# A change to a kernel

A Trainium2 kernel in raw Bass. Each change is traced through the code before it is run; then its result is given, and at the end why.

## The inputs

From the reference program:

~~~python
D_MODEL = 1024
BATCH = 1
SEQ = 128
DEPTH = 2
DEC_BATCH = 1
DEC_SEQ = 256
PAST_LEN = 128
GRID_W = 64
N_BRANCH = 4
BRANCH_W = D_MODEL // 4
POOL_GROUPS = 4
POOL_GC = BRANCH_W // POOL_GROUPS
POOL_WINDOWS = (2, 4, 8, 16)
DA_HEADS = 4
DA_HD = BRANCH_W // DA_HEADS
DA_D = DA_HD // 2
FT_GROUPS = 4
FT_GC = BRANCH_W // FT_GROUPS
MLA_HEADS = 4
MLA_NOPE = 64
MLA_ROPE = 32
MLA_V = 64
MLA_QK = MLA_NOPE + MLA_ROPE
Q_LORA = 192
KV_LORA = 128
FFN_HIDDEN = 2816
CONV_W = 3
ROPE_BASE = 10000.0
EPS = 1e-6
Q_BLOCK = 128
GATE_COLS = N_BRANCH * D_MODEL
POOL_COLS = BRANCH_W
DA_COLS = 3 * DA_HEADS * DA_HD
FT_COLS = BRANCH_W
MLA_COLS = Q_LORA + KV_LORA + MLA_ROPE
IN_COLS = GATE_COLS + POOL_COLS + DA_COLS + FT_COLS + MLA_COLS
IN_SPLITS = [GATE_COLS, GATE_COLS + POOL_COLS, GATE_COLS + POOL_COLS + DA_COLS,
             GATE_COLS + POOL_COLS + DA_COLS + FT_COLS]
kernel_name = 'hybrid_diffusion_prefix_trunk_step'
~~~

The reference program's inputs, by name, type and shape:

~~~text
x_prompt: float32 [1, 128, 1024]
x_sample: float32 [1, 256, 1024]
c: float32 [1, 1024]
c_ctx: float32 [1024]
cache_diff_k: float32 [1, 2, 128, 4, 64]
cache_diff_v: float32 [1, 2, 128, 4, 64]
cache_mla_ckv: float32 [1, 2, 128, 128]
cache_mla_krope: float32 [1, 2, 128, 32]
w_ada: float32 [2, 1024, 6144]
b_ada: float32 [2, 6144]
g_norm1: float32 [2, 1024]
g_norm2: float32 [2, 1024]
w_in: float32 [2, 1024, 5728]
pool_w: float32 [2, 4, 64, 64]
pool_scale: float32 [2, 256]
diff_qnorm: float32 [2, 32]
diff_knorm: float32 [2, 32]
diff_lambda: float32 [2, 4, 32]
diff_subln: float32 [2, 64]
mla_qa_norm: float32 [2, 192]
w_uq: float32 [2, 192, 384]
mla_kv_norm: float32 [2, 128]
w_ukv: float32 [2, 128, 512]
mla_qnorm: float32 [2, 96]
mla_knorm: float32 [2, 96]
w_branch: float32 [2, 4, 256, 1024]
w_out: float32 [2, 1024, 1024]
w_up: float32 [2, 1024, 5632]
conv_w: float32 [2, 3, 5632]
conv_b: float32 [2, 5632]
w_down: float32 [2, 2816, 1024]
~~~

## The kernel

This version passes the check below. Parts that the changes do not touch are left out, as marked.

~~~python
import math
from contextlib import ExitStack
import concourse.bass as bass
from concourse import mybir
F32 = mybir.dt.float32
F32R = mybir.dt.float32r
ACT = mybir.ActivationFunctionType
ALU = mybir.AluOpType
AX = mybir.AxisListType.X
P = 128
D = 1024
KD = D // P
DEPTH = 2
CTX, LAT, PAST = 128, 256, 128
L0 = CTX
TOK = CTX + LAT
GRID_W = 64
HEADS = 4
HD = 64
DAD = 32
QKW = 96
NOPE, ROPE, VW = 64, 32, 64
QL, KVL = 192, 128
FFN = 2816
FB = FFN // P
EPS = 1e-6
WINDOWS = (2, 4, 8, 16)
UNIT = KD * P
SLOTS = 4
U_MIX, U_GATE, U_BR, U_OUT, U_UP, U_DN = 13, 32, 8, 8, 2 * FB, 3 * KD
G0 = U_MIX
B0 = G0 + U_GATE
O0 = B0 + U_BR
P0 = O0 + U_OUT
D0 = P0 + U_UP
UNITS = D0 + U_DN
SKIP = 7
ADA = 48
HEAD = 16
START_ADA = 6
WARM = 11
CHUNK = (1, 0, 2, 3, 4, 5)
ADA_ORDER = [(0, 0, k) for k in range(KD)] + [(0, 1, k) for k in range(KD)]
for _at, _q in ((0, 4), (0, 5), (1, 3), (1, 5)):
    ADA_ORDER += [(_at, _q, k) for k in range(KD)]
ADA_AT = {unit: c for c, unit in enumerate(ADA_ORDER)}
READ_AT = {pair: n for n, pair in enumerate([(0, 0), (0, 1), (0, 4), (0, 5), (1, 3), (1, 5)])}
RING = HEAD
RING_STEPS = (20, 22)
RING_LOADS = (18, 20, 22)
RING_BRANCHES = ((0, 2), (2, 3))
NORM_ADA = (24, 40)
HOLE_ADA = 32
ROWS = [(0, q, e) for q in (2, 3) for e in range(KD)]
ATTN_BLOCKS = len(ROWS)
ROWS += [(1, q, e) for q in range(3) for e in range(KD)]
MLP_BLOCKS = len(ROWS)
ROWS += [(1, 4, e) for e in range(KD)]
ROWS_DONE = {pair: 2 * ROWS.index((*pair, KD - 1)) + 2 for pair in ((0, 2), (0, 3), (1, 0), (1, 1), (1, 2), (1, 4))}
DOWN_LAST = (2, 2, 1, 1, 1, 1, 1, 1)
HOLE_LOW = 3
ROW_LOADS = (0, 1, 3, 5, 7, 9, 11, 13, 14, 16, 18, 20)
MIX_ROWS = ({10: 2, 11: 2, 12: 2, 13: 1, 14: 1, 15: 2, 16: 1, 17: 2, 18: 1, 19: 1, 20: 1, 21: 1, 22: 1},
            {u: 1 for u in range(5, 21)})
STEP_ROWS = ({0: 1, 1: 1, 2: 1, 3: 1, 13: 2, 14: 2, 15: 2, 16: 2, 17: 2}, {})
BR = (4, 5, 2, 3, 6, 7, 0, 1)
STRIP = 32
PREP_GATES = 8
SCORE_BANK = (2, 3, 6, 7)
SINGLE = (16, 17)
UQ_BANK, UK_BANK = (3, 2, 6, 7), (2, 6, 7, 4)
FOURIER_BANK, POOL_BANK = (5, 2, 6), (3, 7)
STEPS = 24
MIX = ["xa0", "xa1", "q0", "q1", "k0", "k1", "xc0", "xc1", "v0", "v1", "cq", "ckv", "cqr"]
PJ = {n: i for i, n in enumerate(("xa0", "xa1", "xc0", "xc1", "q0", "q1", "k0", "k1", "cq", "ckv", "cqr"))}
SPLIT_ORDER = (0, 1, 4, 5, 2, 3, 6, 7)
SQUARES = 5
BRANCH = [(d, n) for d in range(2) for n in range(3)] + [(0, 3), (1, 3)] + [(d, n) for d in range(2, KD) for n in range(4)]
BRANCH_BANK = [(0, 1, 3, 6, 2, 4, 5)[use % 7] for use in range(len(BRANCH))]
OUT_BANK = (2, 5, 4, 0)
SUM_BANK = (4, 3)
GATED = 4
MERGED_AT = [BRANCH.index((d, 3)) + 1 for d in range(KD)]
HEAD_PARAMS = 8 + 8 + ADA
PCOL, _n = {}, 0
for _name, _w in (("g1", 8), ("g2", 8), ("b_ada", ADA), ("conv_w", 3 * 2 * FB), ("conv_b", 2 * FB),
                  ("pool_scale", 2), ("qn", 1), ("kn", 1), ("subln", 1), ("one_minus_init", 1),
                  ("lam_init", 1), ("lam", 4 * DAD), ("qa_a", 1), ("qa_b", 1), ("kvn", 1),
                  ("mqn", 1), ("mkn", 1), ("w_uq_a", HEADS * QKW), ("w_uq_b", HEADS * QKW),
                  ("w_ukv", HEADS * (NOPE + VW)), ("pool_w", 2 * P)):
    PCOL[_name] = (_n, _n + _w)
    _n += _w
PW = _n
SQUARED = ("q0", "q1", "k0", "k1", "cq", "ckv", "cqr")
CCOL = {n: (i * P, (i + 1) * P) for i, n in enumerate(("ones", "ident", "ones32", "ones64"))}
CCOL["dft"] = (4 * P, 6 * P)
CCOL["cos"] = (6 * P, 8 * P)
CCOL["sin"] = (8 * P, 10 * P)
CCOL["spread"] = (10 * P, 11 * P)
CW = 11 * P
ROTATE = [j ^ 8 for j in range(32)]
TF_C = 2 * TOK
PAD = 8
PADDED = TOK + 3 * PAD
HALF_C, HALF_L = CTX // 2 + 1, LAT // 2 + 1
HALVES = HALF_C + HALF_L
TF_L = TF_C + 2 * HALF_C
TW = TF_L + 2 * 2 * HALF_L
HC = 2 * PAST + HEADS * HD + PAST + PAST
def mod_bank(layer, q):
    return 7, 2 * P * (q % 2)
def score_bank(i, m):
    return SCORE_BANK[2 * (i % 2) + m] if i < 12 else SCORE_BANK[i % 2 if i not in SINGLE else 0]
def half(h):
    return slice(h % 2 * NOPE, h % 2 * NOPE + NOPE)
class Links:
    def __init__(self, eng, sem):
        self.eng, self.sem, self.n = eng, sem, 0
    def __call__(self, ins):
        self.n += 1
        return ins.then_inc(self.sem, 1)
    def wait(self, but=0):
        self.eng.wait_ge(self.sem, self.n - but)
def program(nc, stream, start_w, ada_w, ada_rows, start_ada, params, caches, consts, time_consts, x_in, cond,
            y_out, k_out, v_out, ckv_out, krope_out):
    ctx = ExitStack()
    with ctx:
        def tile(name, width, offset, dt=F32, parts=P):
            offset = -(-offset // 32) * 32
            return nc.alloc_sbuf_tensor_at(name, [parts, width], dt, offset=offset), offset + 4 * width
        def sem(name):
            return ctx.enter_context(nc.semaphore(name))
        def blocks(t, width=TOK):
            return t[:, :].rearrange("p (k t) -> p k t", t=width)
# ... lines 135 to 137 left out
        late_t, _ = tile("gated_late", KD * TOK, o)
# ... lines 139 to 194 left out
        rt_t, rt_end = tile("rope_tmp", 2 * LAT, nc.sbuf_usable_end - 4 * 2 * LAT - 32)
        assert o <= rt_end - 4 * 2 * LAT and rt_end <= nc.sbuf_usable_end, (o, nc.sbuf_usable_end)
        brh_t, o = tile("branch_hi", 6 * TOK, att, F32R)
        brl_t, _ = tile("branch_lo", 8 * TOK, first_at, F32R)
# ... lines 199 to 206 left out
        headb_t, _ = tile("ada_head_b", HOLE_LOW * UNIT, alo_at)
# ... lines 208 to 244 left out
        cond_rows = nc.dram_tensor("cond_rows", (2, P, KD), F32, kind="Internal").ap()
# ... lines 246 to 266 left out
        EPSC, NEGLAM, GSUB = small[:, 0:1], small[:, 1:2], small[:, 2:3]
        def pc(name, a=0, b=None, p0=0, p1=P):
            lo, hi = PCOL[name]
            return par[p0:p1, lo + a:(hi if b is None else lo + b)]
        def cc(name, p0=0, p1=P, a=0, b=None):
            lo, hi = CCOL[name]
            return cn[p0:p1, lo + a:(hi if b is None else lo + b)]
        def strip(g):
            return slice(32 * g, 32 * g + 32)
        def head_sums():
            return cn[:, CCOL["ones32"][0]:CCOL["ones32"][1]:4]
        def head_spread(g):
            return cn[strip(g), CCOL["spread"][0]:CCOL["spread"][1]]
        def row_spread(g):
            return cn[strip(g), CCOL["ident"][0] + 32 * g:CCOL["ident"][0] + 32 * g + 1].to_broadcast([32, QKW])
        bank = [ctx.enter_context(nc.psum_tensor(f"bank{i}", [P, 512], F32)) for i in range(8)]
        RANGES = ((0, CTX, 0), (L0, TOK, 1))
        TILES = (0, L0, L0 + P)
# ... lines 285 to 302 left out
        tc_loaded, stored, y_stored = sem("tc_loaded"), sem("stored"), sem("y_stored")
        hi_ready, lo_ready, unit_done, ada_done = sem("hi_ready"), sem("lo_ready"), sem("unit_done"), sem("ada_done")
        act_own, dve_own, pool_own = sem("act_own"), sem("dve_own"), sem("pool_own")
        cond_exp, cond_ready, eps_ready = sem("cond_exp"), sem("cond_ready"), sem("eps_ready")
# ... lines 307 to 332 left out
        FROM = 1
        block = ctx.enter_context(nc.Block())
        @block.sync
        def _(sp):
            def load_ring(n):
                if n < 2:
                    sp.wait_ge(rows_read, 2 * ATTN_BLOCKS)
                else:
                    sp.wait_ge(ada_done, RING + n - 1)
                c = RING + n
                sp.dma_start(ada[n % 2][:, :], ada_w[c - HEAD:c - HEAD + 1, :, :].rearrange("a p n -> (a p) n")).then_inc(ring_loaded[n % 2], 16)
            def load_norm_ada(l, n):
                c = NORM_ADA[l] + n
                sp.dma_start(norm_ada[n][:, :], ada_w[c - HEAD:c - HEAD + 1, :, :].rearrange("a p n -> (a p) n")
                             ).then_inc(norm_ada_loaded[n // 4], 16)
            def load_hole_ada(n):
                c = HOLE_ADA + n
                sp.dma_start(hole[n], ada_w[c - HEAD:c - HEAD + 1, :, :].rearrange("a p n -> (a p) n")
                             ).then_inc(hole_ada_loaded[n // 4], 16)
            def load_rows(b):
                if b < 2:
                    sp.wait_ge(ada_done, HEAD)
                else:
                    sp.wait_ge(rows_read, 2 * (b - 1))
                    if b in (ATTN_BLOCKS, ATTN_BLOCKS + 1):
                        sp.wait_ge(ada_done, RING + KD)
                sp.dma_start(ada[b % 2][:, :], ada_rows[b:b + 1, :, :].rearrange("a p n -> (a p) n")).then_inc(rows_loaded[b % 2], 16)
            row, row_ops = 0, 0
            def load_rows_behind(ops, end):
                nonlocal row, row_ops
                row_ops += ops
                while row < end and 2 * (row - 1) <= row_ops:
                    load_rows(row)
                    row += 1
            def load_spread(out):
                sp.dma_start(out[:, :], cond_rows.rearrange("t p k -> (t p k)").unsqueeze(0).to_broadcast([P, 2 * D])
                             ).then_inc(attn_spread, 16)
# ... lines 370 to 376 left out
            for j in range(KD):
                if j >= START_ADA:
                    sp.wait_ge(ada_done, 2 * (j - START_ADA + 1))
                sp.dma_start(start_ada_buf[j % START_ADA][:, :], start_ada[j:j + 1, :, :].rearrange("a p n -> (a p) n")
                             ).then_inc(start_ada_loaded[j % START_ADA], 16)
                sp.dma_start(start_raw[j][:, :], start_w[j:j + 1, :, :].rearrange("a p n -> (a p) n")
                             ).then_inc(start_w_loaded[j], 16)
            for l in range(DEPTH):
                def load_unit(u, i=0):
                    n = l * UNITS + i * SLOTS + u - SKIP
                    if n >= SLOTS:
                        sp.wait_ge(unit_done, FROM + SKIP + n - SLOTS + 1)
                    sp.dma_start(raw[n % SLOTS][:, :],
                                 stream[n:n + 1, :, :].rearrange("a p n -> (a p) n")
                                 ).then_inc(raw_loaded[n % SLOTS], 16)
                def load_params(c0, c1, done):
                    sp.dma_start(par[:, c0:c1], params[l:l + 1, :, c0:c1].rearrange("a p n -> (a p) n")).then_inc(done, 16)
# ... lines 394 to 423 left out
                for u in range(first_step + SLOTS + STEPS, O0 + SLOTS):
                    load_unit(u)
                    if l == 0 and u == B0 + SLOTS:
                        load_ring(6)
                        load_ring(7)
# ... lines 429 to 440 left out
                for i in range(U_UP // SLOTS):
                    for j in range(SLOTS):
                        load_unit(P0 + SLOTS + j, i)
                    if l < DEPTH - 1 and i >= 1:
                        load_rows_behind(2, MLP_BLOCKS)
                    if l < DEPTH - 1 and i == 1:
                        sp.wait_ge(gate2_ready, l + 1)
                        sp.dma_start(par[:, 0:HEAD_PARAMS], params[l + 1:l + 2, :, 0:HEAD_PARAMS].rearrange("a p n -> (a p) n")
# ... lines 449 to 471 left out
                def sum_squares(n):
                    at = (l * 2 + n - 1) * SQUARES
                    pool.wait_ge(sq_ready, at + 2)
                    own(nc.gpsimd.tensor_tensor(wide[:, 0:2, :], wide[:, 0:2, :], wide[:, 2:4, :], ALU.add))
                    pool.wait_ge(sq_ready, at + 3)
                    own(nc.gpsimd.tensor_tensor(wide[:, 4, :], wide[:, 4, :], wide[:, 5, :], ALU.add))
                    own.wait(1)
                    own(nc.gpsimd.tensor_tensor(wide[:, 0, :], wide[:, 0, :], wide[:, 1, :], ALU.add))
                    own.wait()
                    nc.gpsimd.tensor_tensor(wide[:, 0, :], wide[:, 0, :], wide[:, 4, :], ALU.add).then_inc(sq_summed, 1)
# ... lines 482 to 544 left out
        def _(act):
            def A(out, in_, func, **kw):
                return nc.scalar.activation(out, in_, func, **kw)
            def logs():
                nc.scalar.preload_act_table_set("natural_log_exp_and_others")
            def tanhs():
                nc.scalar.preload_act_table_set("exp_and_others")
# ... lines 552 to 555 left out
            def square(k, n=2):
                A(wide[:, k:k + n, :], x[:, k:k + n, :], ACT.Square).then_inc(sq_ready, 1)
# ... lines 558 to 561 left out
            for l in range(DEPTH):
                def split(u, i=0):
                    n = l * UNITS + i * SLOTS + u - SKIP
                    s = n % SLOTS
                    act.wait_ge(raw_loaded[s], 16 * (n // SLOTS + 1))
                    if n >= SLOTS:
                        act.wait_ge(unit_done, FROM + SKIP + n - SLOTS + 1)
                    A(whi[s][:, :], raw[s][:, :], ACT.Copy).then_inc(hi_ready, 1)
                def rstds(items, after={}):
                    for i in range(len(items) + 1):
                        if i < len(items):
                            out, ss, width, ready, (semaphore, count) = items[i]
                            act.wait_ge(semaphore, count)
                            own(A(out, ss, ACT.Ln, scale=1.0 / width, bias=EPSC[0:out.shape[0]]))
                        if i >= 1:
                            out, ready = items[i - 1][0], items[i - 1][3]
                            own.wait(1 if i < len(items) else 0)
                            A(out, out, ACT.Exp, scale=-0.5).then_inc(ready, 1)
                        if i in after:
                            after[i]()
                def norm(n):
# ... lines 583 to 586 left out
                    A(rsn, rsn, ACT.Exp, scale=-0.5).then_inc(rstd_ready, 1)
                    if n == 0 and l > 0:
                        act.wait_ge(shift_ready, l)
                    for k in range(KD):
                        if n == 0 and l == 0:
                            start_high(k)
                            act.wait_ge(start_shift, k + 1)
# ... lines 594 to 597 left out
                def start_high(j):
                    act.wait_ge(start_w_loaded[j], 16)
                    A(start_hi[j][:, :], start_raw[j][:, :], ACT.Copy).then_inc(start_w_hi, 1)
# ... lines 601 to 626 left out
                def gate(g):
                    u = G0 + g
                    act.wait_ge(unit_done, FROM + l * UNITS + u + 1)
                    if g < PREP_GATES:
                        A(gates[g], bank[u % 2][:, 0:TOK], ACT.Copy).then_inc(gate_ready, 1)
                    else:
                        A(gates[g], bank[u % 2][:, 0:TOK], ACT.Tanh, scale=0.5).then_inc(gate_ready, 1)
# ... lines 634 to 679 left out
                def turn_out(i):
                    act.wait_ge(turned, l * STEPS + i + 1)
                    act.wait_ge(av_done, FROM + l * STEPS // 2 + i // 2)
                    n = P if (i // 4) % 3 == 0 else 3 * P
                    A(pts[i % 2][:, 0:n], bank[4][:, 0:n], ACT.Copy).then_inc(turned_out, 1)
                def split_branch(n):
                    b = SPLIT_ORDER[n]
                    A(branch_hi[b], brs[:, BR[b], :], ACT.Copy).then_inc(br_hi, 1)
                for i in range(STEPS):
# ... lines 689 to 711 left out
                    if i == 16:
# ... lines 713 to 715 left out
                        tanhs()
                    if i == 19 and l == 0:
                        act.wait_ge(rows_read, 2 * ATTN_BLOCKS)
                    gate(PREP_GATES + i)
# ... lines 720 to 770 left out
                for u in range(3, U_DN + 1):
                    if u < U_DN:
                        split(D0 + u)
                    if l < DEPTH - 1 and u in (10, 16, 22):
                        k = 2 * ((u - 9) // 5)
                        act.wait_ge(x2_ready, FROM + l * KD + k + 2)
                        square(k)
                    if l < DEPTH - 1 and u == U_DN:
                        logs()
                        for k in (KD - 2, KD - 1):
# ... lines 781 to 785 left out
        def _(dve):
            V = nc.vector
# ... lines 788 to 801 left out
                V.sem_inc(s, FROM + 1)
            turned_mod = blocks(rt_t, STRIP)
            for h in range(2):
                dve.wait_ge(x_loaded[h], 16)
                xs = x[:, 4 * h + 2:4 * h + 4, :]
                V.tensor_tensor(wide[:, 4 * h + 2:4 * h + 4, :], xs, xs, ALU.mult).then_inc(start_sq_dve, 1)
                dve.wait_ge(start_sq_dve, h + 1)
                dve.wait_ge(start_sq_act, h + 1)
                V.tensor_tensor(wide[:, 4 * h:4 * h + 2, :], wide[:, 4 * h:4 * h + 2, :], wide[:, 4 * h + 2:4 * h + 4, :],
                                ALU.add).then_inc(start_sq_sum, 1)
            own = Links(dve, dve_own)
            row_op = 0
            for l in range(DEPTH):
                def split(u, i=0):
                    n = l * UNITS + i * SLOTS + u - SKIP
                    s = n % SLOTS
                    dve.wait_ge(hi_ready, n + 1)
                    V.tensor_tensor(wlo[s][:, :], raw[s][:, :], whi[s][:, :].bitcast(F32), ALU.subtract).then_inc(lo_ready, 1)
                def low(out, full, high):
                    return V.tensor_tensor(out, full, high.bitcast(F32), ALU.subtract)
                def modulation(at, q):
                    b, c0 = mod_bank(at, q)
                    k0, t0 = 8 * CHUNK[q], LAT if q == 4 else 0
                    dve.wait_ge(ada_done, ADA_AT[at, q, KD - 1] + 1)
                    own.wait()
                    V.transpose(rt_t[:, t0:t0 + KD * STRIP], bank[b][:, c0:c0 + KD * STRIP]).then_inc(mod_read, 1)
                    dve.wait_ge(mod_read, FROM + READ_AT[at, q] + 1)
                    ins = V.tensor_tensor(mod[:, k0:k0 + KD, :], turned_mod[:, t0 // STRIP:t0 // STRIP + KD, 0:2],
                                          pc("b_ada", k0, k0 + KD).unsqueeze(2).to_broadcast([P, KD, 2]), ALU.add)
                    if q == 5:
                        ins.then_inc(gate2_ready, 1)
                    else:
                        own(ins)
                def row_products(n, tile, out):
                    nonlocal row_op
                    for o in range(row_op, row_op + n):
                        b, t = o // 2, o % 2
                        _, q, e = ROWS[b]
                        if t == 0:
                            dve.wait_ge(rows_loaded[b % 2], 16 * (b // 2 + 1))
                        at = 8 * CHUNK[q] + e
                        if o > 0:
                            dve.wait_ge(rows_read, o)
                        V.scalar_tensor_tensor(out[:, :], ada[b % 2][:, :], 1.0, tile[:, t, :], ALU.mult, ALU.mult,
                                               accum_out=mod[:, at, t:t + 1]).then_inc(rows_read, 1)
                    row_op += n
                def split_and_rows(u):
                    split(u)
                    if u in MIX_ROWS[l]:
                        dve.wait_ge(attn_spread, 16 * l + 16)
                        row_products(MIX_ROWS[l][u], spread_mix, prod_mix_t)
                def row_bias(at, q):
                    k0 = 8 * CHUNK[q]
                    dve.wait_ge(rows_read, ROWS_DONE[at, q])
                    bias = bias_t[:, k0:k0 + KD] if at > l else pc("b_ada", k0, k0 + KD)
                    ins = V.tensor_tensor(mod[:, k0:k0 + KD, :], mod[:, k0:k0 + KD, :],
                                          bias.unsqueeze(2).to_broadcast([P, KD, 2]), ALU.add)
                    if (at, q) == (1, 1):
                        ins.then_inc(shift_ready, 1)
                    else:
                        own(ins)
                def scales(out, k0, gain):
                    own.wait()
                    own(V.scalar_tensor_tensor(out, mod[:, k0:k0 + KD, :], 1.0,
                                               pc(gain).unsqueeze(2).to_broadcast([P, KD, 2]), ALU.add, ALU.mult))
                def norm(n):
                    scale, shift = (sc1, mod[:, 0:8, :]) if n == 0 else (sc2, mod[:, 24:32, :])
                    own.wait()
                    dve.wait_ge(rstd_ready, l * 2 + n + 1)
                    for k in range(KD + 1):
                        if k < KD:
                            for a, b, c in RANGES:
                                ins = V.scalar_tensor_tensor(wide[:, k, a:b], x[:, k, a:b], scale[:, k, c:c + 1],
                                                             rsn[:, a:b], ALU.mult, ALU.mult)
                            ins.then_inc(norm_full, 1)
                        if k == 1 and n == 0 and l > 0:
                            dve.wait_ge(ada_done, HOLE_ADA + HOLE_LOW)
                        if k >= 1:
                            dve.wait_ge(norm_hi, (l * 2 + n) * KD + k)
                            for a, b, c in RANGES:
                                ins = V.scalar_tensor_tensor(alo[:, k - 1, a:b], wide[:, k - 1, a:b], shift[:, k - 1, c:c + 1],
                                                             ahi[:, k - 1, a:b].bitcast(F32), ALU.add, ALU.subtract)
                            ins.then_inc(norm_lo, 1)
                def start_low(j):
                    dve.wait_ge(start_w_hi, j + 1)
                    V.tensor_tensor(start_lo[j][:, :], start_raw[j][:, :], start_hi[j][:, :].bitcast(F32), ALU.subtract
                                    ).then_inc(start_w_lo, 1)
                def start_norm(j):
                    c0 = j * 2 * STRIP
                    turned_block = rt_t[:, c0:c0 + 2 * STRIP].rearrange("p (b c) -> p b c", c=STRIP)
                    dve.wait_ge(ada_done, 2 * (j + 1))
                    turn = V.transpose(rt_t[:, c0:c0 + 2 * STRIP], bank[7][:, c0:c0 + 2 * STRIP])
                    if j < KD - 1:
                        turn.then_inc(start_read, 1)
                        dve.wait_ge(start_read, j + 1)
                    else:
                        turn.then_inc(mod_read, 2)
                        dve.wait_ge(mod_read, FROM + 2)
                    V.tensor_tensor(mod[:, j:2 * KD:KD, :], turned_block[:, :, 0:2],
                                    pc("b_ada", 0, 2 * KD)[:, j:2 * KD:KD].unsqueeze(2).to_broadcast([P, 2, 2]), ALU.add
                                    ).then_inc(start_shift, 1)
                    dve.wait_ge(start_shift, j + 1)
                    own(V.scalar_tensor_tensor(sc1[:, j:j + 1, :], mod[:, KD + j:KD + j + 1, :], 1.0,
                                               pc("g1", j, j + 1).unsqueeze(2).to_broadcast([P, 1, 2]), ALU.add, ALU.mult))
                    own.wait()
                    dve.wait_ge(rstd_ready, 1)
                    for a, b, c in RANGES:
                        ins = V.scalar_tensor_tensor(wide[:, j, a:b], x[:, j, a:b], sc1[:, j, c:c + 1], rsn[:, a:b],
                                                     ALU.mult, ALU.mult)
                    ins.then_inc(norm_full, 1)
                    start_low(j)
                    dve.wait_ge(norm_hi, j + 1)
                    for a, b, c in RANGES:
                        ins = V.scalar_tensor_tensor(alo[:, j, a:b], wide[:, j, a:b], mod[:, j, c:c + 1],
                                                     ahi[:, j, a:b].bitcast(F32), ALU.add, ALU.subtract)
                    ins.then_inc(norm_lo, 1)
                if l == 0:
                    dve.wait_ge(head_par_loaded, 16)
                    for j in range(KD):
                        start_norm(j)
                    for u in range(SKIP, SKIP + 3):
                        split(u)
                else:
                    dve.wait_ge(shift_ready, l)
                    norm(0)
                    modulation(l, 3)
                def lambdas():
                    lam = pc("lam").rearrange("p (a b d) -> p a b d", a=2, b=2)
                    lp = lamp_t[:, :].rearrange("p (a d) -> p a d", a=2)
                    dve.wait_ge(par_loaded, 32 * l + 32)
                    own(V.tensor_tensor(lp, lam[:, :, 0, :], lam[:, :, 1, :], ALU.mult))
                    own.wait()
                    V.reduce_sum(small[:, 4:6], lp, AX).then_inc(lam_prod, 1)
                    dve.wait_ge(lam_exp, l + 1)
                    own(V.tensor_tensor(small[:, 1:2], small[:, 7:8], small[:, 6:7], ALU.subtract))
                    own.wait()
                    own(V.tensor_tensor(NEGLAM, NEGLAM, pc("lam_init"), ALU.subtract))
                    own(V.tensor_tensor(GSUB, pc("subln"), pc("one_minus_init"), ALU.mult))
                for u in range(1 if l else SKIP + 1, U_MIX):
                    split_and_rows(u + 2)
                    if u == U_MIX - 4:
                        lambdas()
                    if u == U_MIX - 2:
                        for i, (name, gain) in enumerate((("q0", "qn"), ("q1", "qn"), ("k0", "kn"), ("k1", "kn"))):
                            dve.wait_ge(da_spread, l * 4 + i + 1)
                            r = pj[:, PJ[name], :]
                            V.scalar_tensor_tensor(r, r, pc(gain), bank[2 + i][:, 0:TOK], ALU.mult, ALU.mult).then_inc(da_normed, 1)
                    if u == U_MIX - 1:
                        for i, (n0, n1) in enumerate((("q0", "q1"), ("k0", "k1"))):
                            dve.wait_ge(da_normed, l * 4 + 2 * i + 2)
                            dve.wait_ge(da_roped, FROM + l * 2 + i)
                            xs = pj[:, PJ[n0]:PJ[n1] + 1, L0:TOK]
                            tmp = rt_t[:, :].rearrange("p (b t) -> p b t", b=2)
                            own(V.stream_shuffle(tmp, xs, ROTATE))
                            own.wait()
                            own(V.tensor_tensor(tmp, tmp, cc("sin").unsqueeze(1).to_broadcast([P, 2, LAT]), ALU.mult))
                            own(V.tensor_tensor(xs, xs, cc("cos").unsqueeze(1).to_broadcast([P, 2, LAT]), ALU.mult))
                            own.wait()
                            V.tensor_tensor(xs, xs, tmp, ALU.add).then_inc(da_roped, 1)
                dve.wait_ge(prs, l * 3 + 2)
                r = pj[:, PJ["ckv"], :]
                own(V.scalar_tensor_tensor(r, r, pc("kvn"), z_t[:, 0:TOK], ALU.mult, ALU.mult))
                dve.wait_ge(prs, l * 3 + 3)
                r = pj[:, PJ["cq"], :]
                own(V.scalar_tensor_tensor(r, r, pc("qa_a"), rs_t[:, 4 * TOK:5 * TOK], ALU.mult, ALU.mult))
                own.wait()
                r = pj[0:NOPE, PJ["cqr"], :]
                V.scalar_tensor_tensor(r, r, pc("qa_b", p1=NOPE), rs_t[0:NOPE, 4 * TOK:5 * TOK], ALU.mult, ALU.mult
                                       ).then_inc(ckv_normed, 1)
                split_and_rows(G0 + 2)
                split_and_rows(G0 + 3)
                split_and_rows(G0 + 4)
                dve.wait_ge(mix_out, (l + 1) * U_MIX)
                src = pj[NOPE:QKW, PJ["cqr"], :].unsqueeze(1).to_broadcast([ROPE, HEADS, TOK])
                V.tensor_copy(km[NOPE:QKW, :, :], src).then_inc(kr_copied, 1)
                src = ca[NOPE:QKW, HC - PAST:HC].unsqueeze(1).to_broadcast([ROPE, HEADS, PAST])
                V.tensor_copy(kmp[NOPE:QKW, :, :], src).then_inc(kr_copied, 1)
                dve.wait_ge(uk_done, l * 5 + 1)
                for h in range(2):
                    ins = V.tensor_copy(kmp[0:NOPE, h:HEADS:2, :], bank[2][half(h), 0:2 * PAST].rearrange("p (h t) -> p h t", h=2))
                ins.then_inc(uk_out, 1)
# ... lines 983 to 1018 left out
                def attention_out(i):
                    n, c0 = (2 if i < 12 else 6), TILES[(i // 4) % 3]
                    dve.wait_ge(av_done, FROM + (l * STEPS + i + 1) // 2)
                    if l == 0 and i == 15:
                        dve.wait_ge(rows_read, 2 * ATTN_BLOCKS)
                    V.tensor_copy(brs[:, BR[n]:BR[n] + 2, c0:c0 + P],
                                  bank[5][:, 0:2 * P].rearrange("p (b t) -> p b t", b=2)).then_inc(av_out, 1)
                def low_branch(n):
                    b = SPLIT_ORDER[n]
                    dve.wait_ge(br_hi, l * 8 + n + 1)
                    low(brl[:, BR[b], :], brs[:, BR[b], :], branch_hi[b]).then_inc(br_lo, 1)
                def maxima(i):
                    maps = 2 if i < 12 else 1
                    n = P if (i // 4) % 3 == 0 else 3 * P
                    c = 8 + 8 * (i % 2)
                    dve.wait_ge(scores_done, l * STEPS + i + 1)
                    for m in range(maps):
                        own(V.reduce_max(small[:, c + m:c + m + 1], bank[score_bank(i, m)][:, 0:n], AX))
                    own.wait()
                    V.tensor_scalar(small[:, c + 2:c + 2 + maps], small[:, c:c + maps],
                                    -(DAD if i < 12 else QKW) ** -0.5, None, ALU.mult).then_inc(nm_ready, 1)
                for i in range(STEPS):
# ... lines 1041 to 1046 left out
                    elif i % 2 == 0:
                        maxima(i)
                        maxima(i + 1)
                    if i >= 3 and (i - 3) % 4 == 3:
                        attention_out(i - 3)
                    if 3 <= i < 7:
# ... lines 1053 to 1081 left out
                def merged_low(d):
                    dve.wait_ge(mrg_hi, l * KD + d + 1)
                    V.scalar_tensor_tensor(mlo[:, d, :], msum[:, d % 4, :], 0.5, mhi[:, d, :].bitcast(F32),
                                           ALU.mult, ALU.subtract).then_inc(mrg_lo, 1)
                for d, n in BRANCH:
# ... lines 1087 to 1096 left out
                    V.scalar_tensor_tensor(gated[d % GATED][:, n, :], gates[n * KD + d], 1.0,
                                           bank[branch_bank[4 * d + n]][:, 0:TOK],
                                           ALU.add, ALU.mult).then_inc(gated_ready, 1)
                    if n == 3 and 1 <= d < KD - 1:
                        split(B0 + d + 2)
                        if d == KD - 2:
# ... lines 1103 to 1108 left out
                def residual(d, b, gate0, done):
                    for a, e, c in RANGES:
                        ins = V.scalar_tensor_tensor(x[:, d, a:e], bank[b][:, a:e], mod[:, gate0 + d, c:c + 1], x[:, d, a:e],
                                                     ALU.mult, ALU.add)
                    ins.then_inc(done, 1)
# ... lines 1114 to 1163 left out
                for d in range(KD):
                    for u in range(3 * d, 3 * d + 3):
                        if u + 3 < U_DN:
                            split(D0 + u + 3)
                        if l < DEPTH - 1:
                            row_products(DOWN_LAST[d] if u == 3 * d + 2 else 1, spread, prod_t)
                    if d == KD - 1 and l < DEPTH - 1:
                        split(UNITS)
                        split(UNITS + 1)
                    dve.wait_ge(unit_done, FROM + l * UNITS + D0 + 3 * d + 3)
                    residual(d, d % 4, 40, x2_ready)
                if l < DEPTH - 1:
                    row_bias(1, 1)
                    row_bias(1, 2)
                    split(UNITS + 2)
        @block.tensor
        def _(pe):
            T = nc.tensor
            def modulate(w, c):
                at, q, k = ADA_ORDER[c]
                b, c0 = mod_bank(at, q)
                n = 2 * P
                for strip in range(4):
                    p0 = STRIP * strip
                    ins = T.matmul(bank[b][p0:p0 + STRIP, c0:c0 + n], conds[:, k, :], w[:, strip * n:(strip + 1) * n],
                                   start=k == 0, stop=k == KD - 1)
                ins.then_inc(ada_done, 1)
            def ring_units(n0, n1):
                if n0 == 0:
                    pe.wait_ge(mod_read, FROM + READ_AT[0, 4])
                for n in range(n0, n1):
                    pe.wait_ge(ring_loaded[n % 2], 16 * (n // 2 + 1))
                    modulate(ada[n % 2], RING + n)
            def norm_units(l):
                pe.wait_ge(mod_read, FROM + READ_AT[l, 5])
                for n in range(KD):
                    if n % 4 == 0:
                        pe.wait_ge(norm_ada_loaded[n // 4], 64 * (l + 1))
                    modulate(norm_ada[n], NORM_ADA[l] + n)
            def hole_units():
                pe.wait_ge(mod_read, FROM + READ_AT[1, 3])
                for n in range(KD):
                    if n % 4 == 0:
                        pe.wait_ge(hole_ada_loaded[n // 4], 64)
                    modulate(hole[n], HOLE_ADA + n)
            pe.wait_ge(ones_loaded, 16)
            for l in range(DEPTH):
                def unit_ready(u, i=0):
                    n = l * UNITS + i * SLOTS + u - SKIP
                    pe.wait_ge(hi_ready, n + 1)
                    pe.wait_ge(lo_ready, n + 1)
                def dense(out, u, ws, hi, lo, first=True, last=True):
                    s = (l * UNITS + u - SKIP) % SLOTS
                    n = len(ws)
                    for k, w in enumerate(ws):
                        T.matmul(out, wb[s][0][:, w, :], hi[k], start=first and k == 0, stop=False)
                        T.matmul(out, wb[s][0][:, w, :], lo[k], start=False, stop=False)
                        ins = T.matmul(out, wb[s][1][:, w, :], hi[k], start=False, stop=last and k == n - 1)
                    return ins
                HI = [ahi[:, k, :] for k in range(KD)]
                LO = [alo[:, k, :] for k in range(KD)]
                def group(u, banks, hi, lo, wait, lag=0):
                    half = KD // 2
                    outs = [bank[b][:, 0:TOK] for b in banks]
                    for k in range(KD):
                        wait(k)
                        for q in range(2):
                            if k == 0:
                                unit_ready(u + q)
                            ins = dense(outs[q], u + q, [k], hi[k:k + 1], lo[k:k + 1], k == 0, k == KD - 1)
                            if k == KD - 1:
                                ins.then_inc(unit_done, 1)
                        at = k - lag
                        if 0 <= at < half:
                            if at == 0:
                                unit_ready(u + 2)
                            dense(outs[2], u + 2, [at], hi[at:at + 1], lo[at:at + 1], at == 0, False)
                    dense(outs[2], u + 2, range(half, KD), hi[half:], lo[half:], first=False).then_inc(unit_done, 1)
                def square_sums(n):
                    out, at = bank[SUM_BANK[n]][:, 0:TOK], (l * 2 + n - 1) * SQUARES
                    pe.wait_ge(sq_summed, l * 2 + n)
                    T.matmul(out, cc("ones"), wide[:, 0, :], start=True, stop=False)
                    pe.wait_ge(sq_ready, at + SQUARES - 1)
                    T.matmul(out, cc("ones"), wide[:, KD - 2, :], start=False, stop=False)
                    pe.wait_ge(sq_ready, at + SQUARES)
                    T.matmul(out, cc("ones"), wide[:, KD - 1, :], start=False, stop=True).then_inc(ss_done, 1)
                def start_squares():
                    for _ in range(WARM):
                        T.matmul(bank[6][:, 0:P], cc("ones"), cc("ones"), start=True, stop=True)
                    for h in range(2):
                        pe.wait_ge(start_sq_sum, h + 1)
                        for k in (4 * h, 4 * h + 1):
                            ins = T.matmul(bank[4][:, 0:TOK], cc("ones"), wide[:, k, :], start=k == 0, stop=k == 5)
                    ins.then_inc(ss_done, 1)
                def start_modulate(j):
                    w = start_ada_buf[j % START_ADA]
                    pe.wait_ge(start_ada_loaded[j % START_ADA], 16 * (j // START_ADA + 1))
                    if j >= 1:
                        pe.wait_ge(start_read, j)
                    n = 2 * STRIP
                    for k in range(KD):
                        for strip in range(4):
                            p0, c = STRIP * strip, (k * 4 + strip) * n
                            ins = T.matmul(bank[7][p0:p0 + STRIP, j * n:(j + 1) * n], conds[:, k, :], w[:, c:c + n],
                                           start=k == 0, stop=k == KD - 1)
                    ins.then_inc(ada_done, 2)
                def start_products(j):
                    outs = [bank[u][:, 0:TOK] for u in range(SKIP)]
                    cols = [slice(u * P, (u + 1) * P) for u in range(SKIP)]
                    pe.wait_ge(start_w_hi, j + 1)
                    pe.wait_ge(norm_hi, j + 1)
                    for u in range(SKIP):
                        T.matmul(outs[u], start_hi[j][:, cols[u]], HI[j], start=j == 0, stop=False)
                    pe.wait_ge(start_w_lo, j + 1)
                    pe.wait_ge(norm_lo, j + 1)
                    for u in range(SKIP):
                        T.matmul(outs[u], start_hi[j][:, cols[u]], LO[j], start=False, stop=False)
                        ins = T.matmul(outs[u], start_lo[j][:, cols[u]], HI[j], start=False, stop=j == KD - 1)
                        if j == KD - 1:
                            ins.then_inc(unit_done, 1)
                if l == 0:
                    start_squares()
                    pe.wait_ge(cond_ready, 1)
                    start_modulate(0)
                    start_modulate(1)
                    for j in range(KD):
                        start_products(j)
                        if j + 2 < KD:
                            start_modulate(j + 2)
                else:
                    square_sums(0)
                    hole_units()
                    group(0, (0, 1, 2), HI, LO, lambda k: pe.wait_ge(norm_lo, l * 2 * KD + k + 1))
                def values(u):
                    unit_ready(u)
                    unit_ready(u + 1)
                    half = KD // 2
                    for t, c0 in enumerate(TILES):
                        if t != 1:
                            pe.wait_ge(mix_out, l * U_MIX + u - 1 + t // 2 if l or t else 1)
                        out = bank[(u + t // 2) % 2][:, (t % 2) * 2 * P:(t % 2) * 2 * P + 2 * P]
                        for k in range(KD):
                            h, lw = ahi[:, k, c0:c0 + P], alo[:, k, c0:c0 + P]
                            wh, wl = wv[(l * UNITS + u - SKIP + k // half) % SLOTS]
                            T.matmul(out, h, wh[:, k % half, :], start=k == 0, stop=False)
                            T.matmul(out, h, wl[:, k % half, :], start=False, stop=False)
                            ins = T.matmul(out, lw, wh[:, k % half, :], start=False, stop=k == KD - 1)
                            if t == 2 and k in (half - 1, KD - 1):
                                ins.then_inc(unit_done, 1)
                for u in range(3 if l else SKIP, U_MIX):
                    if MIX[u] == "v0":
                        values(u)
                    elif MIX[u] in PJ:
                        if u == U_MIX - 3:
                            pe.wait_ge(consts_loaded, 16)
                            pe.wait_ge(psq, l * 7 + 4)
                            for i in range(4):
                                ins = T.matmul(bank[2][strip(i), 0:TOK], head_sums(), wide[:, i, :], start=True, stop=True)
                            ins.then_inc(pss, 1)
                        if u == U_MIX - 2:
                            pe.wait_ge(prs, l * 3 + 1)
                            for i in range(4):
                                T.matmul(bank[2 + i][:, 0:TOK], head_spread(i), rs_t[strip(i), 0:TOK],
                                         start=True, stop=True).then_inc(da_spread, 1)
                        unit_ready(u)
                        pe.wait_ge(mix_out, l * U_MIX + u - 1 if l or u > SKIP else 2)
                        dense(bank[u % 2][:, 0:TOK], u, range(KD), HI, LO).then_inc(unit_done, 1)
                def gate(g):
                    u = G0 + g
                    unit_ready(u)
                    if g < 2:
                        pe.wait_ge(mix_out, (l + 1) * U_MIX - 1 + g)
                    else:
                        pe.wait_ge(gate_ready, l * U_GATE + g - 1)
                    dense(bank[u % 2][:, 0:TOK], u, range(KD), HI, LO).then_inc(unit_done, 1)
                gate(0)
                pe.wait_ge(mod_read, FROM + 2 if l == 0 else FROM + READ_AT[1, 3] + 1)
                pe.wait_ge(psq, l * 7 + 7)
                T.matmul(bank[7][:, 0:TOK], cc("ones"), wide[:, 5, :], start=True, stop=True).then_inc(pss, 1)
                T.matmul(bank[6][:, 0:TOK], cc("ones"), wide[:, 4, :], start=True, stop=False)
                T.matmul(bank[6][:, 0:TOK], cc("ones", 0, NOPE), wide[0:NOPE, 6, :], start=False, stop=True).then_inc(pss, 1)
                gate(1)
                pe.wait_ge(prs, (l + 1) * 3)
                pe.wait_ge(ckv_normed, l + 1)
                for h in range(HEADS):
                    T.matmul(bank[4 + h][0:QKW, 0:TOK], pc("w_uq_a", h * QKW, (h + 1) * QKW), pj[:, PJ["cq"], :],
                             start=True, stop=False)
                for h in range(HEADS):
                    T.matmul(bank[4 + h][0:QKW, 0:TOK], pc("w_uq_b", h * QKW, (h + 1) * QKW, 0, NOPE), pj[0:NOPE, PJ["cqr"], :],
                             start=False, stop=True).then_inc(uq_done, 1)
                gate(2)
                wk = pc("w_ukv").rearrange("p (h c) -> p h c", h=HEADS)
                def latent_values(t):
                    src = ca[:, 512:512 + PAST] if t == 3 else pj[:, PJ["ckv"], TILES[t]:TILES[t] + P]
                    return T.matmul(bank[3][:, (t % 2) * 256:(t % 2) * 256 + 256].rearrange("p (h c) -> p h c", h=HEADS),
                                    src, wk[:, :, NOPE:], start=True, stop=True)
                pe.wait_ge(uqsq, l + 1)
                for h in range(HEADS):
                    ins = T.matmul(bank[4][strip(h), 0:TOK], cc("ones", 0, QKW, 0, 32), wide[0:QKW, h, :], start=True, stop=True)
                ins.then_inc(uqss, 1)
                for h in range(HEADS):
                    ins = T.matmul(bank[2][half(h), h // 2 * PAST:(h // 2 + 1) * PAST], wk[:, h, 0:NOPE], ca[:, 512:512 + PAST],
                                   start=True, stop=True)
                ins.then_inc(uk_done, 1)
                latent_values(0)
                latent_values(1).then_inc(vm_done, 1)
                gate(3)
                pe.wait_ge(uqrs, l + 1)
                for h in range(HEADS):
                    T.matmul(bank[4 + h // 2][half(h), 0:TOK], wk[:, h, 0:NOPE], pj[:, PJ["ckv"], :],
                             start=True, stop=True).then_inc(uk_done, 1)
                pe.wait_ge(vm_out, l * 2 + 1)
                pe.wait_ge(uk_out, l * 5 + 1)
                for h in range(HEADS):
                    T.matmul(bank[UQ_BANK[h]][0:QKW, 0:TOK], row_spread(h), rs_t[strip(h), TOK:2 * TOK],
                             start=True, stop=True).then_inc(uq_spread, 1)
                gate(4)
                pe.wait_ge(uksq, (l + 1) * 2)
                pe.wait_ge(uk_out, (l + 1) * 5)
# ... lines 1383 to 1445 left out
                def scores(i):
                    qt, h = (i // 4) % 3, i % 4
                    q0 = TILES[qt]
                    q, out = qm[0:QKW, h, q0:q0 + P], bank[score_bank(i, 0)]
                    if qt == 0:
                        ins = T.matmul(out[:, 0:P], q, km[0:QKW, h, 0:CTX], start=True, stop=True)
                    else:
                        T.matmul(out[:, 0:LAT], q, km[0:QKW, h, L0:TOK], start=True, stop=True)
                        ins = T.matmul(out[:, LAT:LAT + PAST], q, kmp[0:QKW, h, :], start=True, stop=True)
                    ins.then_inc(scores_done, 1)
                def turn(i):
                    pe.wait_ge(probs_ready, l * STEPS + i + 1)
                    pe.wait_ge(turned_out, FROM + l * STEPS + i)
                    n = 1 if (i // 4) % 3 == 0 else 3
                    for k in range(n):
                        ins = T.transpose(bank[4][:, k * P:(k + 1) * P], exps[:, i % 2, 0, k * P:(k + 1) * P], cc("ident"))
                    ins.then_inc(turned, 1)
# ... lines 1463 to 1480 left out
                for i in range(STEPS):
# ... lines 1482 to 1485 left out
                    if i in SINGLE:
                        pe.wait_ge(exp_done, l * STEPS + i)
                        scores(i)
                    elif i >= 12 and i % 2 == 0:
                        pe.wait_ge(exp_done, l * STEPS + i)
                        if i == 18:
# ... lines 1492 to 1504 left out
                    gate(PREP_GATES + i)
                    if i >= 3 and i % 2 == 1:
                        weigh(i - 2)
                    if l == 0 and i in RING_STEPS:
                        n = 2 * RING_STEPS.index(i)
                        ring_units(n, n + 2)
# ... lines 1511 to 1525 left out
                for d, n in BRANCH:
# ... lines 1527 to 1531 left out
                    if (d, n) == (0, 2):
                        weigh(STEPS - 1)
                    if l == 0 and (d, n) in RING_BRANCHES:
                        c = 4 + 2 * RING_BRANCHES.index((d, n))
                        ring_units(c, c + 2)
                MH = [mhi[:, k, :] for k in range(KD)]
                ML = [mlo[:, k, :] for k in range(KD)]
                pe.wait_ge(gated_ready, FROM + (l + 1) * KD * 4 - 4)
                group(O0, OUT_BANK[0:3], MH, ML, lambda k: pe.wait_ge(mrg_lo, l * KD + k + 1), lag=2)
                pe.wait_ge(gated_ready, FROM + (l + 1) * KD * 4)
                for d in range(3, KD):
# ... lines 1543 to 1547 left out
                norm_units(l)
                group(P0, (0, 1, 2), HI, LO, lambda k: pe.wait_ge(norm_lo, (l * 2 + 1) * KD + k + 1))
                for j in range(3, SLOTS):
                    unit_ready(P0 + j)
# ... lines 1552 to 1568 left out
def _constants():
# ... lines 1570 to 1572 left out
    def put(name, a):
        cn[:a.shape[0], CCOL[name][0]:CCOL[name][0] + a.shape[1]] = a
# ... lines 1575 to 1585 left out
    for name, fn in (("cos", np.cos), ("sin", np.sin)):
# ... lines 1587 to 1589 left out
        put(name, np.tile(np.concatenate([s * rows, rows, s * cols, cols]), (4, 1)))
# ... lines 1591 to 1605 left out
def kernel(**inputs):
# ... lines 1607 to 1611 left out
    def units(a, n):
        k = a.shape[0] // P
        return a.reshape(k, P, n, P).transpose(2, 1, 0, 3).reshape(n, P, k * P)
# ... lines 1615 to 1618 left out
    for l in range(DEPTH):
# ... lines 1620 to 1643 left out
        def put(name, a):
            a = np.asarray(a)
            par[l, :a.shape[0], PCOL[name][0]:PCOL[name][0] + a.shape[1]] = a
# ... lines 1647 to 1652 left out
        put("qn", np.tile(w["diff_qnorm"][l], 4)[:, None])
        put("kn", np.tile(w["diff_knorm"][l], 4)[:, None])
        put("subln", np.tile(w["diff_subln"][l], 2)[:, None])
# ... lines 1656 to 1691 left out
    args = {k: nc.dram_tensor(k, v.shape, F32, kind="ExternalInput").ap() for k, v in arrays.items()}
    args |= {k: nc.dram_tensor(k, v, F32, kind="ExternalOutput").ap() for k, v in outs.items()}
# ... lines 1694 to 1704 left out
~~~

## The check

Each version is built for the chip and then run in the instruction-level simulator with its race detector on. The run must end, and the outputs must be finite and agree with the reference within bounds. A version can fail by a data race, a semaphore race, a deadlock, NaN or inf, wrong values, a read of memory that it has not written, or a refusal by the build. The simulator fills memory that was never written with NaN and refuses most reads of bytes that still belong to an earlier tile. The race detector takes semaphore waits and drains, with what follows from them, as order. Queue order serves between TensorE's matmuls and transposes, except in the row-tile case below; on another engine it does not order a compute instruction's write after an earlier compute instruction's read, whatever the distance. It also counts as data races, when nothing orders them, two engines on one PSUM bank and 32-partition quadrant, reads included; two matmuls from different row tiles of one tiling mode into one bank and quadrant; and two Pool instructions in which different Q7 cores both read or both write the same 16 partitions, the cores being counted from each operand's start partition. A wait on an engine's compute instruction covers its earlier compute instructions. Most reads of SBUF or PSUM bytes last written under another tensor's name are refused, padding included.

## Change 1, to the kernel above

~~~diff
--- before.py
+++ after.py
@@ -1258,8 +1258,6 @@
                 def start_modulate(j):
                     w = start_ada_buf[j % START_ADA]
                     pe.wait_ge(start_ada_loaded[j % START_ADA], 16 * (j // START_ADA + 1))
-                    if j >= 1:
-                        pe.wait_ge(start_read, j)
                     n = 2 * STRIP
                     for k in range(KD):
                         for strip in range(4):
@@ -1286,10 +1284,13 @@
                     pe.wait_ge(cond_ready, 1)
                     start_modulate(0)
                     start_modulate(1)
-                    for j in range(KD):
+                    start_products(0)
+                    for j in range(2, KD, 2):
+                        start_modulate(j)
+                        start_modulate(j + 1)
+                        start_products(j - 1)
                         start_products(j)
-                        if j + 2 < KD:
-                            start_modulate(j + 2)
+                    start_products(KD - 1)
                 else:
                     square_sums(0)
                     hole_units()
~~~

### Trace

1. Hunk list.
   - Hunk 1 deletes `if j >= 1: pe.wait_ge(start_read, j)` from `start_modulate`. That is the TensorE-side wait on semaphore `start_read`, ahead of writes to `bank[7]`.
   - Hunk 2 reorders TensorE's layer-0 prologue to modulate 0, modulate 1, products 0, then for j = 2, 4, 6: modulate j, modulate j+1, products j-1, products j; and last products 7. It touches `bank[7]`, banks 0 to 6, `ada_done` and the `start_ada_buf` slots.

2. Is every block still done once and in order? The trips give modulates 2,3 / products 1,2; modulates 4,5 / products 3,4; modulates 6,7 / products 5,6; then products 7. All eight of each appear in ascending order. `start=j == 0` therefore still opens the groups in banks 0 to 6 and `stop=j == KD - 1` closes them, and each bank gets its `unit_done` from products 7.

3. Can the new order hang? `start_modulate(j)` now waits only for `start_ada_loaded[j % START_ADA]`.
   - Slots 0 to 5 load without an `ada_done` wait. The load for j = 6 waits for `ada_done` 2, met by modulate 0; the load for j = 7 waits for 4, met by modulate 1.
   - `start_products(1)` needs `norm_hi` 2, which needs `start_norm(1)`, whose `dve.wait_ge(ada_done, 2 * (j + 1))` asks for 4, reached long before.
   - `start_products(7)` needs `ada_done` 16, reached by modulate 7, which is issued before products 5.
   
   No cycle appears in the printed lines.

4. Are the `start_ada_buf` slots safe? Slot 0 is overwritten for j = 6 only after `ada_done` 2, carried by modulate 0's last matmul. MATMULs complete in program order, so its reads are over. Slot 1 is guarded the same way by value 4. The shared count stays sound: only TensorE increments it in the printed start code, by 2 per block.

5. What did the deleted wait order? The write is `T.matmul(bank[7][p0:p0 + STRIP, j * n:(j + 1) * n], ...)` with n = 64 and p0 = 0, 32, 64, 96, so every block writes all four quadrants of bank 7. The read is `V.transpose(rt_t[:, c0:c0 + 2 * STRIP], bank[7][:, c0:c0 + 2 * STRIP])`, over 128 partitions and columns 64j to 64j+63, signalled by `turn.then_inc(start_read, 1)`. In the old code modulate j waited for `start_read` to reach j, that is, for the VectorE read of block j-1 to end.

6. Does disjoint column placement suffice? For block 0 the read covers columns 0 to 63, and modulate 1 writes columns 64 to 127. The bytes differ, but the bank is 7 and the quadrants are the same. The Trainium skill's PSUM page says a TensorE write and a VectorE read in one bank and quadrant collide even at disjoint columns, and that the hardware does not arbitrate. The check counts such a pair as a data race.

7. Does anything else order block 0's read against modulate 1? Before its transpose, VectorE waits for `ada_done` 2, which modulate 0 posts. TensorE then issues modulate 1 after only `start_ada_loaded[1]`, a load whose SP path for j = 1 has no wait on VectorE. The first TensorE wait that depends on VectorE's transpose of block 0 is `pe.wait_ge(norm_hi, 1)` inside products 0, which comes after modulate 1. So neither access precedes the other by any wait: 32 matmuls into bank 7 and one transpose from it are unordered.

8. A middle trip: modulates 2 and 3 come after products 0. Products 0's `norm_lo` wait of 1 orders transpose 0 before them. Transpose 1 needs `ada_done` 4, posted by modulate 1, and is not covered by products 0, so it is unordered with modulates 2 and 3. The last trip repeats this: products 3 and 4 precede modulates 6 and 7, which orders transposes 0 to 4, but transpose 5 needs only `ada_done` 12 and runs free against them. Transpose 6 needs 14, so it also runs free against modulate 7.

9. Might values break as well? Each block's `start=k == 0` clears only bits, over bank 7's quadrants, and earlier blocks are already complete, so their data stays. On bytes alone the numbers would be right. VectorE still waits on `start_read` for its own transpose, so the `rt_t` block is read after it is written.

10. Weighing: order, loads and accumulation hold. The bank 7 overlap of modulate 1 with transpose 0 lacks any ordering on every schedule, since the replacement interleave puts no wait between them. Forecast: the race detector reports a PSUM bank conflict between TensorE and VectorE on bank 7 in the layer-0 prologue.

Verdict before the run: it fails with a data race (chance of passing: 3 in 100).

### Result

The version failed with a data race.

~~~text
PsumBankConflict: PSUM bank conflict (core 0): PE WRITE(bank7) and the earlier DVE READ(bank7) both use PSUM bank 7, partitions 0-31, and nothing orders them: the earlier instruction is DVE instruction #10 and engine PE is only synchronized with DVE instructions through #9.
Prior Instruction I-3066 : DVE StreamTranspose wait:S[ada_done]>=2 out=[dt.float32@rope_tmp_99_set:[[512, 128], [1, 64]]] in=[dt.float32@bank7_set:[[512, 128], [1, 64]]]  update:S[start_read]++1
Current Instruction I-6078 :  PE Matmult wait:S[start_ada_loaded1]>=16 out=[dt.float32@bank7_set+64:[[512, 32], [1, 64]]] in=[dt.float32@start_ada1_145_set:[[2048, 128], [1, 64]], dt.float32@cond_silu_75_set:[[256, 128], [1, 32]]] start_tensor_calc=True stop_tensor_calc=False tile_size=(128, 32) tile_position=(0, 0) 
~~~

## Trying a fix

Step 7 found this: the PE Matmult writing bank7+64 is modulate 1, and DVE instruction #10, waiting for `ada_done` 2, is transpose 0. PE is synchronized only through #9. Each modulate from 1 to 7 can be made to wait for the preceding transpose; restoring the deleted `start_read` wait also covers step 8's pairs.

~~~diff
--- before.py
+++ after.py
@@ -1259,4 +1259,6 @@
                     w = start_ada_buf[j % START_ADA]
                     pe.wait_ge(start_ada_loaded[j % START_ADA], 16 * (j // START_ADA + 1))
+                    if j >= 1:
+                        pe.wait_ge(start_read, j)
                     n = 2 * STRIP
                     for k in range(KD):
~~~

Modulate j now follows transposes 0 to j-1, while the paired order stays. The new risk is a deadlock: modulate j+1 precedes products j-1 and waits for transpose j. That transpose needs `ada_done` 2(j+1), already posted, and the earlier `start_norm` calls, which wait on no products in the printed lines. The largest count, 7, is reached by transpose 6. Left-out ScalarE lines are the small remaining doubt. Chance of passing: 95 in 100.

The patched version passed the check.

The pass confirms the restored order over bank 7, and that the paired order ends with right values in the simulator; it was not run on a chip. The patch cures the fault and keeps hunk 2, but takes back hunk 1: the second modulate of a pair again waits for VectorE's transpose of the first. Another place to mend is `dve.wait_ge(ada_done, 2 * (j + 1))`, raised to a pair's second block, with the `start_read` wait kept between pairs.

## Why change 1 failed

The rule, on the Trainium skill's PSUM page and in the check alike, is that two engines may not be on one bank and quadrant unordered, reads included. Before the change, the `start_read` wait ahead of each modulate from 1 to 7 supplied that order.

A chip could be harmed too, where the two accesses overlap in time (not run): that page says the collision raises `PSUM_COLLISION` and colliding readers mostly get wrong data.

The trace in hindsight. Steps 6 and 7 decided it, and both hold: same bank and quadrants despite disjoint columns, then no wait ahead of modulate 1 that depends on transpose 0. Step 8's later overlaps follow from the code but were not run, since the failing run stopped at the first pair. Its list is incomplete: transpose 2 against modulate 3, transpose 3 against modulates 4 and 5, and transpose 4 against modulate 5 are unordered in the same way. The restored wait covers all of them, as it stands ahead of every modulate from 1 to 7. Step 9 is wrong in one detail: for block 7 VectorE waits for its transpose on `mod_read`, not on `start_read`; the read of `rt_t` is ordered all the same. The patched version keeps the block order of step 2 and ended with right values. It has one more wait than the changed code ahead of each modulate from 1 to 7, so its ending also supports step 3.

To carry over. When a TensorE wait is removed or matmul blocks sharing a PSUM bank are reordered, check for every block that a semaphore wait or a drain, or what follows from them, orders each access by another engine, read or write, against the TensorE writes in that bank and quadrant; disjoint columns do not separate them.
